# A change to a kernel

A Trainium2 kernel in raw Bass. Each change is traced through the code before it is run; then its result is given, and at the end why.

## The inputs

From the reference program:

~~~python
D_MODEL = 1024
BATCH = 1
SEQ = 1024
DEPTH = 1
DEC_BATCH = 8
DEC_SEQ = 8
PAST_LEN = 2048
PAGE_SIZE = 128
N_Q_HEADS = 8
N_KV_HEADS = 2
HEAD_DIM = 64
WINDOW = 128
ATTN_BLOCK = 128
N_MLSTM_HEADS = 4
MLSTM_HEAD_DIM = 128
MLSTM_CHUNK = 64
N_GROUPS = 4
EXPERTS_PER_GROUP = 8
N_EXPERTS = N_GROUPS * EXPERTS_PER_GROUP
TOP_K = 2
D_EXPERT = 512
MOE_BLOCK = 128
EPS = 1e-6
NEG_INF = -1e30
ATTN_Q_W = N_Q_HEADS * HEAD_DIM
ATTN_KV_W = N_KV_HEADS * HEAD_DIM
MLSTM_W = N_MLSTM_HEADS * MLSTM_HEAD_DIM
SPLITS = [ATTN_Q_W, ATTN_KV_W, ATTN_KV_W, MLSTM_W, MLSTM_W, MLSTM_W, MLSTM_W, N_MLSTM_HEADS, N_MLSTM_HEADS, D_MODEL, D_MODEL]
D_IN_PROJ = sum(SPLITS)
kernel_name = "hybrid_swa_mlstm_hmoe_step"
_drawn_inputs = setup_inputs
def setup_inputs(seed: int = 0) -> dict:
    key = jax.random.key(seed)
    ks = jax.random.split(key, 32)
    f32 = jnp.float32
    L = DEPTH
    H, dm = N_MLSTM_HEADS, MLSTM_HEAD_DIM
    w_buf = min(WINDOW, PAST_LEN)
    def nrm(k, shape, scale):
        return jax.random.normal(k, shape, f32) * scale
    return {
        "x_prompt": nrm(ks[0], (BATCH, SEQ, D_MODEL), 1.0),
        "x_sample": nrm(ks[1], (DEC_BATCH, DEC_SEQ, D_MODEL), 1.0),
        "cache_k": nrm(ks[2], (L, DEC_BATCH, w_buf, N_KV_HEADS, HEAD_DIM), 1.0),
        "cache_v": nrm(ks[3], (L, DEC_BATCH, w_buf, N_KV_HEADS, HEAD_DIM), 1.0),
        "state_C": nrm(ks[4], (L, DEC_BATCH, H, dm, dm), 0.1),
        "state_n": nrm(ks[5], (L, DEC_BATCH, H, dm), 0.1),
        "state_m": nrm(ks[6], (L, DEC_BATCH, H), 1.0),
        "attn_norm_w": 1.0 + nrm(ks[7], (L, D_MODEL), 0.02),
        "w_in": nrm(ks[8], (L, D_MODEL, D_IN_PROJ), D_MODEL ** -0.5),
        "q_norm_w": 1.0 + nrm(ks[9], (L, HEAD_DIM), 0.02),
        "k_norm_w": 1.0 + nrm(ks[10], (L, HEAD_DIM), 0.02),
        "attn_sinks": nrm(ks[11], (L, N_Q_HEADS), 0.5),
        "mlstm_i_bias": nrm(ks[12], (L, H), 0.1),
        "mlstm_f_bias": jnp.linspace(3.0, 6.0, H, dtype=f32)[None] + nrm(ks[13], (L, H), 0.1),
        "mlstm_norm_w": 1.0 + nrm(ks[14], (L, MLSTM_W), 0.02),
        "w_proj_attn": nrm(ks[15], (L, ATTN_Q_W, D_MODEL), ATTN_Q_W ** -0.5),
        "w_proj_mlstm": nrm(ks[16], (L, MLSTM_W, D_MODEL), MLSTM_W ** -0.5),
        "w_out": nrm(ks[17], (L, D_MODEL, D_MODEL), D_MODEL ** -0.5),
        "ffn_norm_w": 1.0 + nrm(ks[18], (L, D_MODEL), 0.02),
        "w_router_group": nrm(ks[19], (L, D_MODEL, N_GROUPS), D_MODEL ** -0.5),
        "b_router_group": nrm(ks[20], (L, N_GROUPS), 0.01),
        "w_router_expert": nrm(ks[21], (L, D_MODEL, N_EXPERTS), D_MODEL ** -0.5),
        "b_router_expert": nrm(ks[22], (L, N_EXPERTS), 0.01),
        "w_gate_e": nrm(ks[23], (L, N_EXPERTS, D_MODEL, D_EXPERT), D_MODEL ** -0.5),
        "w_up_e": nrm(ks[24], (L, N_EXPERTS, D_MODEL, D_EXPERT), D_MODEL ** -0.5),
        "w_down_e": nrm(ks[25], (L, N_EXPERTS, D_EXPERT, D_MODEL), D_EXPERT ** -0.5),
    }
def setup_inputs(seed=0):
    import zlib
    import numpy as np
    out = dict(_drawn_inputs(seed))
    spreads = {}
    factors = {'b_router_expert': 2.808}
    for name, (base, spread) in spreads.items():
        noise = np.random.default_rng([zlib.crc32(name.encode()), seed]).standard_normal(out[name].shape)
        drawn = base * np.exp(spread * noise) if base else spread * noise
        out[name] = jnp.asarray(drawn.astype(out[name].dtype))
    for name, factor in factors.items():
        out[name] = (out[name] * factor).astype(out[name].dtype)
    return out
~~~

## The kernel

This version passes the check below. Parts that the changes do not touch are left out, as marked.

~~~python
from contextlib import ExitStack, contextmanager
from dataclasses import dataclass
from typing import Callable
import concourse.bass as bass
import numpy as np
from concourse import mybir
F32 = mybir.dt.float32
F32R = mybir.dt.float32r
I32 = mybir.dt.int32
BF16 = mybir.dt.bfloat16
U32 = mybir.dt.uint32
ALU = mybir.AluOpType
ACT = mybir.ActivationFunctionType
AX = mybir.AxisListType
P = 128
# ... lines 16 to 18 left out
TS = 64
SB, ST = 8, 8
T = TP + TS
NT = TP // P
# ... lines 23 to 38 left out
NE = NG * EPG
FE = 512
SLOTS = 96
# ... lines 42 to 78 left out
def project(nc, a, S):
    with ExitStack() as ctx:
# ... lines 81 to 110 left out
        banks += [ctx.enter_context(nc.psum_tensor(f"pj{b}", [P, 512], F32)) for b in range(3, 8)]
# ... lines 112 to 117 left out
        w_hi_ready, w_lo_ready = ([sem(f"w_{n}_ready{v}") for v in range(2)] for n in ("hi", "lo"))
# ... lines 119 to 138 left out
        with nc.Block() as block:
# ... lines 140 to 173 left out
            def _(sp):
# ... lines 175 to 229 left out
            def _(act):
# ... lines 231 to 299 left out
            def _(pool):
# ... lines 301 to 319 left out
            def _(dve):
# ... lines 321 to 337 left out
                def feat_lo(t, r):
                    dve.wait_ge(f_hi_ready, t + 1)
                    if t == NT:
                        for ks in (slice(0, KD - 1), slice(KD - 1, KD)):
                            dve.tensor_tensor(f_side(ks)[:, :, TS:P], f_tile[t % 2][:, ks, 0:TS], feat(f_hi, t, r)[:, ks].bitcast(F32), ALU.subtract)
                    dve.tensor_tensor(feat(f_lo, t, r), f_tile[t % 2][:, :, 0:r], feat(f_hi, t, r).bitcast(F32), ALU.subtract).then_inc(f_lo_ready, 1)
                def split_lo(n):
                    cc, v = n // 2, n % 2
                    w = width[n != 0]
                    dve.wait_ge(w_hi_ready[v], cc + 1)
                    dve.tensor_tensor(w_lo[v][:, :, 0:w], w_ring[v][:, :, 0:w], w_hi[v][:, :, 0:w].bitcast(F32), ALU.subtract).then_inc(w_lo_ready[v], 1)
# ... lines 349 to 359 left out
                def max_rows():
                    dve.wait_ge(ln_ready, 1)
                    rows.link(dve.scalar_tensor_tensor(r_f[:], r_f[:], 0.0, r_x[:], ALU.min, ALU.subtract))
# ... lines 363 to 372 left out
                def difference_rows():
                    dve.wait_ge(ms_ready, NT + 8)
                    rows.link(dve.tensor_tensor(gates[0:H, :], r_i[:], r_b[:], ALU.subtract))
                    rows.link(dve.tensor_tensor(r_i[:], r_b[:], r_m[:], ALU.subtract))
# ... lines 377 to 382 left out
                    rows.link(dve.tensor_tensor(d_last[:], b_last[:], m_last[:], ALU.subtract))
# ... lines 384 to 400 left out
                for t in range(NT + 1):
# ... lines 402 to 404 left out
                    if t == 1:
                        split_lo(0)
                    if t in (5, 7):
                        evacuate(dve, 1, dve.tensor_copy, 0, only=t - 4)
                    if t == 7:
                        split_lo(1)
                feat_lo(NT, TS)
                for n in range(NCH):
# ... lines 413 to 416 left out
                    if n < NCH - 2:
                        split_lo(n + 2)
# ... lines 419 to 427 left out
                    if n == NCH - 2:
                        for j in range(2):
                            dve.wait_ge(wg_hi_ready, j + 1)
                            dve.tensor_tensor(S["wg_lo"][j][:], S["wg"][j][:], S["wg_hi"][j][:].bitcast(F32), ALU.subtract).then_inc(wg_lo_ready, 1)
                gate_columns()
            @block.tensor
            def _(pe):
                pe.wait_ge(ms_ready, 6)
                def product(cc, v, t, w=CW):
# ... lines 437 to 447 left out
                    for k in range(KD):
                        hi, lo = (f[:, k, t * P:t * P + r] for f in (f_hi, f_lo))
                        pe.matmul(banks[b][:r, :w], hi, w_hi[v][:, k, 0:w], start=(k == 0), stop=False)
                        pe.matmul(banks[b][:r, :w], hi, w_lo[v][:, k, 0:w], start=False, stop=False)
                        ins = pe.matmul(banks[b][:r, :w], lo, w_hi[v][:, k, 0:w], start=False, stop=(k == KD - 1))
# ... lines 453 to 494 left out
                for c, (o, w) in enumerate(GCH[:FIRST_PIECES]):
                    pe.wait_ge(free[c], 3 * (NCH // 2 - 1) + 4)
                    for k in range(KD):
                        hi, lo = f_hi[:, k, o:o + w], f_lo[:, k, o:o + w]
                        pe.matmul(banks[c][:, 0:w], S["wg_hi"][0][:, k, :], hi, start=(k == 0), stop=False)
                        pe.matmul(banks[c][:, 0:w], S["wg_hi"][0][:, k, :], lo, start=False, stop=False)
                        pe.matmul(banks[c][:, 0:w], S["wg_lo"][0][:, k, :], hi, start=False, stop=(k == KD - 1))
# ... lines 502 to 509 left out
    for base, step, cm in ((WIN, -1, 1), (0, 1, -1)):
# ... lines 511 to 528 left out
def mix_prompt(nc, a, S):
    with ExitStack() as ctx:
# ... lines 531 to 542 left out
        w0_raw, w0_lo, w0_hi = (S["w_proj0"][n] for n in ("raw", "lo", "hi"))
        x_hi, x_lo, mixed = S["x_hi"], S["x_lo"], S["mixed"][:].rearrange("p (k t) -> p k t", k=KD)
# ... lines 545 to 558 left out
        e_sb = [sb(f"gate{c}", [P, n]) for c, (_, n) in enumerate(GCH)]
        wg, wg_hi, wg_lo = S["wg"], S["wg_hi"], S["wg_lo"]
        names = """pool_own pool_head dve_own dve_head sq_ready ssq_ready2 rs_ready V1_ready qkn_ready
# ... lines 562 to 565 left out
            w0_loaded w0_hi_ready x_hi_ready""".split()
# ... lines 567 to 570 left out
        wg_loaded, wg_hi_ready, wg_lo_ready = ([sem(f"mp_wg_{n}{j}") for j in range(2)] for n in ("loaded", "hi_ready", "lo_ready"))
# ... lines 572 to 588 left out
        with nc.Block() as block:
            @block.sync
            def _(sp):
# ... lines 592 to 635 left out
            def _(pool):
# ... lines 637 to 656 left out
            def _(act):
# ... lines 658 to 666 left out
                def x_hi_part(part, i):
                    o, n = MERGE_COLS[part]
                    act.copy(x_hi[:, 4 * i:4 * i + 4, o:o + n], mixed[:, 4 * i:4 * i + 4, o:o + n]).then_inc(s["x_hi_ready"], 1)
                def split(t, j):
                    act.wait_ge(wg_loaded[j], 16 * t)
                    act.copy(wg_hi[j][:], wg[j][:]).then_inc(wg_hi_ready[j], 1)
# ... lines 673 to 678 left out
                def tile(t, u, tt, next_head):
# ... lines 680 to 690 left out
                    for kv in range(HKV):
                        if kv and not at(t, 0):
                            split(t, 1)
# ... lines 694 to 707 left out
                    if not at(t, NT - 1):
                        split(t + 1, 0)
# ... lines 710 to 733 left out
            def _(dve):
# ... lines 735 to 737 left out
                def split(t, j):
                    dve.wait_ge(wg_hi_ready[j], t)
                    dve.tensor_tensor(wg_lo[j][:], wg[j][:], wg_hi[j][:].bitcast(F32), ALU.subtract).then_inc(wg_lo_ready[j], 1)
# ... lines 741 to 756 left out
                def x_lo_part(part, i):
                    o, n = MERGE_COLS[part]
                    dve.wait_ge(s["x_hi_ready"], 2 * part + i + 1)
                    dve.tensor_tensor(x_lo[:, 4 * i:4 * i + 4, o:o + n], mixed[:, 4 * i:4 * i + 4, o:o + n],
                                      x_hi[:, 4 * i:4 * i + 4, o:o + n].bitcast(F32), ALU.subtract)
# ... lines 762 to 765 left out
                def tile(t, u, tt, next_head):
# ... lines 767 to 777 left out
                    for kv, X in enumerate((XA, XB)):
# ... lines 779 to 786 left out
                        own.link(dve.tensor_tensor(dsink[:, hs], S["sink"][:, hs], mx[:, hs], ALU.subtract))
# ... lines 788 to 793 left out
                    if not at(t, 0):
                        split(t, 1)
                    dve.wait_ge(s["esink_ready"], t + 1)
                    own.link(dve.tensor_tensor(den[:], den[:], esink[:], ALU.add))
                    own.link(dve.reciprocal(rden[:], den[:]))
# ... lines 799 to 809 left out
                    own.link(dve.reciprocal(d4[:], d4[:]))
# ... lines 811 to 830 left out
                    if not at(t, NT - 1):
                        new_state()
                        split(t + 1, 0)
                        gated_h()
                    else:
                        dve.wait_ge(s["w0_hi_ready"], 1)
                        dve.tensor_tensor(w0_lo[:], w0_raw[:], w0_hi[:].bitcast(F32), ALU.subtract)
# ... lines 838 to 847 left out
            def _(pe):
                I = S["ident"]
                def give(t, j, c, halfway=None):
# ... lines 851 to 856 left out
                    for k in range(KD):
                        if halfway is not None and k == KD // 2:
                            halfway()
                        hi, lo = S["f_hi"][:, k, o:o + w], S["f_lo"][:, k, o:o + w]
                        pe.matmul(bank, wg_hi[j][:, k, :], hi, start=(k == 0), stop=False)
                        pe.matmul(bank, wg_hi[j][:, k, :], lo, start=False, stop=False)
                        ins = pe.matmul(bank, wg_lo[j][:, k, :], hi, start=False, stop=(k == KD - 1))
# ... lines 864 to 878 left out
                def tile(t, u, tt, _):
# ... lines 880 to 946 left out
def sample_and_merge(nc, a, S, R):
    NK = WIN + TS
    with ExitStack() as ctx:
# ... lines 950 to 982 left out
        w_raw = [S["w_proj0"]["raw"], S["w_ring1_raw"]]
        w_lo, w_hi = ([S["w_proj0"][n], at(f"g_w_{n}1", [P, KD, P], dt, S["room_at"] + TILE * (2 + i))]
                      for i, n, dt in ((0, "lo", F32R), (1, "hi", F32R)))
# ... lines 986 to 992 left out
        mixed, x_lo, x_hi = S["mixed"][:].rearrange("p (k t) -> p k t", k=KD), S["x_lo"], S["x_hi"]
# ... lines 994 to 1001 left out
        R.last_gate, R.last_bank = gate[2], MB
        names = """pt_loaded cb_loaded kc_loaded vc_loaded C_loaded n_loaded nT_full n_ready n_turned n_out_ready outs pool_own dve_own numbers_ready ids_ready sq_ready ssq_ready rs_ready qkn_ready V1_ready mT_full qkT_full kcT_full kcT_ready
# ... lines 1004 to 1006 left out
            x_hi_ready x_lo_ready w_hi_ready w_lo_ready a_full a_taken m_full m_taken gate_own merged""".split()
# ... lines 1008 to 1013 left out
        with nc.Block() as block:
            @block.sync
            def _(sp):
# ... lines 1017 to 1020 left out
                def load_gates(m):
                    f, _, o, n, _ = unit(m)
# ... lines 1023 to 1080 left out
            def _(pool):
# ... lines 1082 to 1104 left out
            def _(act):
                def x_split(i):
                    k, o, n = PARTS[i]
                    if i >= 6:
                        act.wait_ge(s[("attnT_ready", "hT_ready")[i - 6]], 1)
                    act.copy(x_hi[:, k:k + 4, o:o + n], mixed[:, k:k + 4, o:o + n]).then_inc(s["x_hi_ready"], 1)
# ... lines 1111 to 1149 left out
                x_split(4)
# ... lines 1151 to 1154 left out
                x_split(5)
# ... lines 1156 to 1165 left out
                x_split(6)
                w_split(8)
                x_split(7)
# ... lines 1169 to 1181 left out
            def _(dve):
                own = Own(dve, s["dve_own"])
                L = own.link
                def x_split(i):
                    k, o, n = PARTS[i]
                    dve.wait_ge(s["x_hi_ready"], i - 3)
                    dve.tensor_tensor(x_lo[:, k:k + 4, o:o + n], mixed[:, k:k + 4, o:o + n], x_hi[:, k:k + 4, o:o + n].bitcast(F32), ALU.subtract).then_inc(s["x_lo_ready"], 1)
                def w_split(n):
                    dve.wait_ge(s["w_hi_ready"], n)
                    dve.tensor_tensor(w_lo[slot(n)][:], w_raw[slot(n)][:], w_hi[slot(n)][:].bitcast(F32), ALU.subtract).then_inc(s["w_lo_ready"], 1)
                def join(m):
                    f, _, o, n, _ = unit(m)
# ... lines 1194 to 1280 left out
                L(dve.tensor_tensor(pair(dsink[:]), sink, pair(mx[:]), ALU.subtract))
# ... lines 1282 to 1288 left out
                L(dve.reciprocal(den[:], den[:]))
                x_split(4)
# ... lines 1291 to 1294 left out
                x_split(5)
# ... lines 1296 to 1303 left out
                L(dve.reciprocal(d4[:], d4[:]))
# ... lines 1305 to 1312 left out
                def update(b):
                    X = update_banks(b)
# ... lines 1315 to 1342 left out
                x_split(6)
# ... lines 1344 to 1350 left out
                x_split(7)
                join(15)
                w_split(9)
                for m in range(FIRST_UNITS, UNITS):
# ... lines 1355 to 1358 left out
                    if m == UNITS - 5:
                        dve.wait_ge(s["m0_hi_ready"], 1)
                        dve.tensor_tensor(R.m0_lo[:], merged0[:, 0, :, :], R.m0_hi[:].bitcast(F32), ALU.subtract)
                    elif UNITS - 5 < m < UNITS - 1:
# ... lines 1363 to 1365 left out
                        dve.tensor_tensor(R.w_out_lo[:, k, :], R.w_out[:, k, :], R.w_out_hi[:, k, :].bitcast(F32), ALU.subtract)
            @block.tensor
            def _(pe):
                I = S["ident"]
                halves = [slice(0, DH), slice(DH, P)]
                def merge(m):
                    _, n, o, w, part = unit(m)
                    if n:
                        pe.wait_ge(s["w_lo_ready"], n)
                    for i, (bank, name) in enumerate(((AB, "a"), (MB, "m"))):
                        if part > 3:
                            pe.wait_ge(s["x_lo_ready"], part + i - 4)
                        if m:
                            pe.wait_ge(s[name + "_taken"], m)
                        for k in range(4 * i, 4 * i + 4):
                            hi, lo = x_hi[:, k, o:o + w], x_lo[:, k, o:o + w]
                            pe.matmul(bank[:, 0:w], w_hi[slot(n)][:, k, :], hi, start=(k % 4 == 0), stop=False)
                            pe.matmul(bank[:, 0:w], w_hi[slot(n)][:, k, :], lo, start=False, stop=False)
                            ins = pe.matmul(bank[:, 0:w], w_lo[slot(n)][:, k, :], hi, start=False, stop=(k % 4 == 3))
# ... lines 1385 to 1461 left out
                def update(b):
# ... lines 1463 to 1465 left out
                    X = update_banks(b)
# ... lines 1467 to 1507 left out
def route(nc, a, S, R, room, banks, sem, first_gate_hi):
    sb = lambda n, s, dt=F32: room.place("r_" + n, s, dt)
    Y, (XT, LG, RK) = banks[0:2], banks[2:]
# ... lines 1511 to 1513 left out
    m_hi, m_lo = ([nc.alloc_sbuf_tensor_at(f"r_merged_{n}{u}", [P, KD, P], F32R, offset=m_at + 4 * KD * P * (2 * i + u)) for u in range(2)]
                  for i, n in enumerate(("hi", "lo")))
# ... lines 1516 to 1530 left out
    both, before = sb("both", [P, NT + 1, NE]), sb("before", [P, NT + 2, NE])
    upper = nc.alloc_sbuf_tensor_at("upper", [P, P], F32, offset=R.spare_at + 4 * KD * (NG + NE))
    cnt, nb, incl, start, home = (sb(n, [P, NE]) for n in ("count", "n_extra", "incl", "extra_row", "home_row"))
    NX = -(-T // SLOTS) - 1
    limits = sb("block_limits", [P, NX])
    NR, MAIN = NT + 1, NT - 1
    pick = junk[:, 0:2 * NR * NE].rearrange("p (j t e) -> p j t e", j=2, e=NE)
    rank, home_row, extra, dest = (sb(n, [P, 2 * NR]) for n in ("rank", "home_of", "extra_of", "dest_f"))
# ... lines 1539 to 1541 left out
    p1, p2, png, pdm, pgs, pgh, pw = (sb("pair_" + n, [P, 2]) for n in ("m1", "m2", "neg_gmax", "m2_m1", "g_sum", "pick", "sum"))
# ... lines 1543 to 1548 left out
    names = """small_loaded m_hi_ready m_ready w_hi_ready w_lo_ready y_full x2_ready ssq_ready rs_ready pool_own dve_own dve_once xh_ready
        xt_full xhT_ready lg_full ng_ready gexp_ready dm_ready d_exp_ready tile_done ranks_full s_hot_ready
        pair_done counts_full home_full home_ready idx_ready consts xn_stored""".split()
    s = {n: sem("r_" + n) for n in names}
    last_scaled, last_joined = sem("r_last_scaled"), sem("r_last_joined")
    R.y_full, R.rows_known, R.last_known = s["y_full"], sem("r_rows_known"), sem("r_last_known")
    R.ordered, order_own = sem("r_ordered"), sem("r_order_own")
    R.row_of = R.dest[:].bitcast(U32)
    def choices_in_order(dve):
        own = Own(dve, order_own)
        L = own.link
        low_row, high_row, swap = rank[:, 0:NR], rank[:, NR:], extra[:, 0:NR]
        w, moved = [R.weight[:, :, j] for j in range(2)], [home_row[:, j * NR:(j + 1) * NR] for j in range(2)]
# ... lines 1562 to 1567 left out
        dve.tensor_tensor(w[0], w[0], moved[0], ALU.subtract)
        L(dve.tensor_tensor(w[1], w[1], moved[1], ALU.subtract))
        dve.tensor_tensor(w[0], w[0], moved[1], ALU.add)
        dve.tensor_tensor(w[1], w[1], moved[0], ALU.add)
        first_of_last, to_end, late = gs[:], m1[:], home_row[:, 0:NR]
# ... lines 1573 to 1580 left out
    R.choices_in_order = choices_in_order
# ... lines 1582 to 1592 left out
    def on_sync(sp):
# ... lines 1594 to 1620 left out
        sp.wait_ge(R.rows_known, 1)
        load_expert(sp, a, R, 1, 1, (2,))
    def on_gpsimd(pool):
# ... lines 1624 to 1637 left out
        c.link(pool.tensor_copy(home[:], iota_i[:, 0:NE]))
# ... lines 1639 to 1657 left out
    def on_scalar(act):
# ... lines 1659 to 1667 left out
        def exps(t, r):
# ... lines 1669 to 1671 left out
            act.activation(dm[:r], dm[:r], ACT.Exp).then_inc(s["d_exp_ready"], 1)
# ... lines 1673 to 1684 left out
        act.wait_ge(s["ng_ready"], MAIN + 1)
        for i in range(2):
            ins = act.activation(ge2[:, i], lg2[:, i, 0:NG], ACT.Exp, bias=png[:, i:i + 1], accum_out=pgs[:, i:i + 1])
        ins.then_inc(s["gexp_ready"], 1)
        act.wait_ge(s["dm_ready"], MAIN + 1)
        act.activation(pdm[:], pdm[:], ACT.Exp).then_inc(s["d_exp_ready"], 1)
    def on_vector(dve):
        K = 22
        def stationary(t):
            r = tile_rows(t)
            dve.wait_ge(s["m_hi_ready"], t)
            dve.tensor_tensor(m_lo[t % 2][:, :, 0:r], merged(t, r), m_hi[t % 2][:, :, 0:r].bitcast(F32), ALU.subtract).then_inc(s["m_ready"], 1)
        def row_of(ap, t, r):
            return ap[:r, NT] if r == TS else ap[:r, bass.ds(t, 1)].rearrange("p o e -> p (o e)")
        def residual(t, u, r, between=lambda: None):
            x2 = row_of(R.x2, t, r)
            dve.wait_ge(x_loaded[t], 16)
            dve.wait_ge(s["y_full"], t + 1)
            dve.tensor_tensor(x2, x2, Y[u][:r, :], ALU.add).then_inc(s["x2_ready"], 1)
            if t + 2 <= NT:
                stationary(t + 2)
            between()
            dve.wait_ge(s["rs_ready"], t + 1)
            dve.wait_ge(s["xn_stored"], t + 1)
            dve.scalar_tensor_tensor(by_k(xh[u][:r]), by_k(x2), rs[:r, 0:1], ffn_w[:r], ALU.mult, ALU.mult).then_inc(s["xh_ready"], 1)
# ... lines 1710 to 1712 left out
        def choose(t, r):
# ... lines 1714 to 1725 left out
            L(dve.tensor_scalar(ghot[:r], ghot[:r], 1.0, -NEG, ALU.subtract, ALU.mult))
# ... lines 1727 to 1735 left out
            dve.tensor_tensor(dm[:r], m2[:r], m1[:r], ALU.subtract).then_inc(s["dm_ready"], 1)
# ... lines 1737 to 1741 left out
            w1, w2 = (R.weight[:r, NT, j:j + 1] if r == TS else R.weight[:r, bass.ds(t, 1), j:j + 1].rearrange("p o e -> p (o e)") for j in range(2))
            dve.wait_ge(s["d_exp_ready"], t + 1)
            L(dve.scalar_tensor_tensor(m1[:r], dm[:r], 1.0, gs[:r], ALU.add, ALU.mult))
            L(dve.reciprocal(w1, m1[:r]))
# ... lines 1746 to 1748 left out
        def step(t, u, r):
            residual(t, u, r)
# ... lines 1751 to 1760 left out
        for i, k in enumerate(LATE_K):
            dve.wait_ge(s["w_hi_ready"], i + 1)
            dve.tensor_tensor(w_lo[:, k, :], w_out[:, k, :], w_hi[:, k, :].bitcast(F32), ALU.subtract).then_inc(s["w_lo_ready"], 1)
        stationary(1)
        dve.wait_ge(s["small_loaded"], 16 * 5)
        dve.wait_ge(s["consts"], 13)
        residual(0, 0, P)
        turned(0, 0, P)
        for t in range(1, NT):
            step(t, t % 2, P)
        once = Own(dve, s["dve_once"])
        L = once.link
        def ranks(banks, t0, nt):
            counted = banks[:, 0:nt * NE].rearrange("p (t e) -> p t e", e=NE)
            for j in range(2):
                L(dve.tensor_tensor(pick[:, j, t0:t0 + nt], counted, hot[:, j, t0:t0 + nt], ALU.mult))
            L(dve.reduce_sum(by_choice(rank)[:, :, t0:t0 + nt], pick[:, :, t0:t0 + nt], axis=AX.X))
        def one_hots(t0, nt):
            for j in range(2):
                ins = dve.tensor_tensor(s_hot[:, j * NR + t0:j * NR + t0 + nt], bc(by_choice(rank)[:, j, t0:t0 + nt], 2, SLOTS),
                                        bc(row[:, 0:SLOTS], 1, nt), ALU.is_equal)
                L(ins)
            dve.sem_inc(s["s_hot_ready"], 1)
        def tokens(t0, nt):
            for j in range(2):
                L(dve.tensor_tensor(hot_tok[:, j, t0:t0 + nt], hot[:, j, t0:t0 + nt], bc(tok[:, t0:t0 + nt], 2, NE), ALU.mult))
        def looked_up(dst, rows, t0, nt):
# ... lines 1788 to 1799 stand in the diff
        L(dve.tensor_tensor(lg2[:, 0], LG[:, 0:NG + NE], bias[:], ALU.add))
        L(dve.tensor_tensor(lg2[:TS, 1], LG[:TS, 64:64 + NG + NE], bias[:TS], ALU.add))
        g, e3 = lg2[:, :, 0:NG], lg2[:, :, NG:].rearrange("p t (g e) -> p t g e", g=NG)
        L(dve.reduce_max(p1[:], g, axis=AX.X))
        dve.tensor_scalar(png[:], p1[:], -1.0, None, ALU.mult).then_inc(s["ng_ready"], 1)
        L(dve.tensor_tensor(pghot[:], g, bc(p1[:], 2, NG), ALU.is_equal))
        L(dve.tensor_tensor(pghot[:], pghot[:], bc(rev[:, 0:NG], 1, 2), ALU.mult))
        L(dve.reduce_max(pgh[:], pghot[:], axis=AX.X))
        L(dve.tensor_tensor(pghot[:], pghot[:], bc(pgh[:], 2, NG), ALU.is_equal))
        L(dve.tensor_scalar(pghot[:], pghot[:], 1.0, -NEG, ALU.subtract, ALU.mult))
        for i in range(2):
            ins = dve.tensor_tensor(pem[:, i].rearrange("p (g e) -> p g e", g=NG), e3[:, i], bc(pghot[:, i], 2, EPG), ALU.add)
        L(ins)
        for j, m in enumerate((p1, p2)):
            h = hot[:, j, MAIN:NR]
            L(dve.reduce_max(m[:], pem[:], axis=AX.X))
            L(dve.tensor_tensor(psc[:], pem[:], bc(m[:], 2, NE), ALU.is_equal))
            L(dve.tensor_tensor(psc[:], psc[:], bc(rev[:], 1, 2), ALU.mult))
            L(dve.reduce_max(pgh[:], psc[:], axis=AX.X))
            L(dve.tensor_tensor(h, psc[:], bc(pgh[:], 2, NE), ALU.is_equal))
            if j == 0:
                L(dve.scalar_tensor_tensor(pem[:], h, 2 * NEG, pem[:], ALU.mult, ALU.add))
        dve.tensor_tensor(pdm[:], p2[:], p1[:], ALU.subtract).then_inc(s["dm_ready"], 1)
        L(dve.memset(hot[TS:P, :, NT, :], 0.0))
        L(dve.tensor_tensor(both[:, MAIN:NR], hot[:, 0, MAIN:NR], hot[:, 1, MAIN:NR], ALU.add))
        L(dve.tensor_tensor(before[:, NT], before[:, MAIN], both[:, MAIN], ALU.add))
# ... lines 1826 to 1836 stand in the diff
        counted = XT[:, 2 * NE:3 * NE]
        L(dve.tensor_tensor(over, bc(counted, 2, NX), bc(limits[:], 1, NE), ALU.is_gt))
        L(dve.reduce_sum(nb[:], over, axis=AX.X))
        dve.wait_ge(s["home_full"], 1)
        dve.tensor_copy(R.token_of[:, 0:NE], Y[1][:SLOTS, 0:NE]).then_inc(s["home_ready"], 1)
        L(dve.memset(start[:], 1.0))
        L(dve.tensor_tensor_scan(incl[:], start[:], nb[:], 0.0, ALU.mult, ALU.add))
# ... lines 1844 to 1849 stand in the diff
        L(dve.scalar_tensor_tensor(dest[:], rank[:], SLOTS - 0.5, extra[:], ALU.is_gt, ALU.mult))
# ... lines 1851 to 1856 stand in the diff
                if k in LATE_K:
                    pe.wait_ge(s["w_lo_ready"], n - len(EARLY_K) + 1)
                hi, lo = R.m0_hi[:, k, :], R.m0_lo[:, k, :]
                for half in range(2):
                    cols = slice(512 * half, 512 * half + 512)
                    pe.matmul(Y[0][:, cols], hi, w_hi[:, k, cols], start=(n == 0), stop=False)
                    pe.matmul(Y[0][:, cols], hi, w_lo[:, k, cols], start=False, stop=False)
                    ins = pe.matmul(Y[0][:, cols], lo, w_hi[:, k, cols], start=False, stop=(n == KD - 1))
            ins.then_inc(s["y_full"], 1)
        def product(t, u, r, half):
            if half == 0:
                pe.wait_ge(s["m_ready"], t + 1)
            cols = slice(512 * half, 512 * half + 512)
            for k in range(KD):
                hi, lo = m_hi[u][:, k, 0:r], m_lo[u][:, k, 0:r]
                pe.matmul(Y[u][:r, cols], hi, w_hi[:, k, cols], start=(k == 0), stop=False)
                pe.matmul(Y[u][:r, cols], hi, w_lo[:, k, cols], start=False, stop=False)
                ins = pe.matmul(Y[u][:r, cols], lo, w_hi[:, k, cols], start=False, stop=(k == KD - 1))
            if half:
                ins.then_inc(s["y_full"], 1)
        def turn(t, u, r):
            pe.wait_ge(s["xh_ready"], t + 1)
# ... lines 1879 to 1892 left out
        with pe.Fori(0, NT // 2 - 1) as tt:
            for u in range(2):
                step(2 * tt + u + 1, 1 - u, P)
        step(NT - 1, 1, P)
        step(NT, 0, TS)
        def count(bank, t0, nt):
            n, tiles = nt * NE, slice(t0, t0 + nt)
            pe.matmul(bank[:, 0:n], upper[:], both[:, tiles].rearrange("p t e -> p (t e)"), start=True, stop=False)
            return pe.matmul(bank[:, 0:n], S["ones"][:], before[:, tiles].rearrange("p t e -> p (t e)"), start=False, stop=True)
        def home_rows(tiles, first, last):
            for t in tiles:
                for j in range(2):
                    ins = pe.matmul(Y[1][:SLOTS, 0:NE], s_hot[:, j * NR + t, :], hot_tok[:, j, t, :],
                                    start=(first and t == 0 and j == 0), stop=(last and t == NT and j == 1))
            return ins
        def spare_products(n):
            for _ in range(n):
                pe.matmul(LG[:SLOTS, P:4 * P], R.first_hi[:, 0, 0:SLOTS], R.first_hi[:, 0, P:4 * P], start=True, stop=True)
        R.spare_products = spare_products
        pe.wait_ge(s["tile_done"], MAIN)
        count(RK, 0, MAIN).then_inc(s["ranks_full"], 1)
        turn(NT, 0, TS)
# ... lines 1915 to 1925 stand in the diff
    return Programs(on_sync, on_gpsimd, on_scalar, on_vector, on_tensor)
def load_piece(sp, a, R, e, u, i, j):
    name, half = ("w_gate_e", "w_up_e", "w_down_e")[i], (KD, KD, FE // P)[i] // 2
    rows = slice(half * j, half * j + half)
    src = a[name][0, bass.ds(e, 1)].rearrange("o (p k) c -> p (o k) c", p=P)
    sp.dma_start(R.w[u][i][:, rows, :], src[:, rows, :]).then_inc(R.w_loaded[u][i][j], 16)
def load_expert(sp, a, R, e, u, parts=(0, 1, 2)):
    for i in parts:
        for j in range(2):
            load_piece(sp, a, R, e, u, i, j)
def experts(nc, a, S, R, room, banks, sem):
    C, KF = KD * SLOTS, FE // P
    X, HT, Up, Y, Gt = banks[0], banks[1][:, 0:512], banks[1][:, 512:1024], banks[2], banks[3:]
    ring = [room.place(f"e_w_hi{n}", [P, PIECE], F32R) for n in range(4)]
    h_hi, h_lo = (room.place(f"e_hT_{n}", [P, KF, SLOTS], F32R) for n in ("hi", "lo"))
    idx = R.idx
    GATE, UP, DOWN = range(3)
    used = 0
    def place(name, shape, dt=F32):
        nonlocal used
        used += 4 * int(np.prod(shape[1:]))
        assert used <= 4 * KD * T
# ... lines 1948 to 1950 left out
    x_hi, x_lo = ([place(f"x_{n}{u}", [P, KD, SLOTS], F32R) for u in range(2)] for n in ("hi", "lo"))
    silu, h = place("silu", [SLOTS, FE]), place("h", [SLOTS, FE])
    low = [[nc.alloc_sbuf_tensor_at(f"e_w_lo{u}{i}", [P, PIECE * 2], F32R, offset=R.w_at[u][i]) for i in range(3)] for u in range(2)]
    NR, NX = NT + 1, MAXB - NE
# ... lines 1955 to 1970 left out
    names = """idx_ready idx_seen xT_full x_hi_ready x_lo_ready silu_ready h_ready hT_full h_hi_ready h_lo_ready
        y_act extra_own label_own numbers_ready choice_ready choice_full experts_known labels_ready""".split()
    s = {n: sem("e_" + n) for n in names}
    xb_loaded, stored = R.xb_loaded, [sem(f"e_stored{u}") for u in range(2)]
    R.numbers_ready = s["numbers_ready"]
# ... lines 1976 to 1979 left out
    hi_ready, lo_ready, done = ([sem(f"e_{n}_{i}") for i in ("gate", "up", "down")] for n in ("w_hi_ready", "w_lo_ready", "done"))
    def raw(i, u, j):
        half = (KD, KD, KF)[i] // 2
        return R.w[u][i][:, half * j:half * j + half, :]
    def lo(i, u, j):
        return low[u][i][:, PIECE * j:PIECE * (j + 1)].rearrange("p (k c) -> p k c", k=(KD, KD, KF)[i] // 2)
    def hi(i, step, j):
        n = 2 * ((i == DOWN) ^ step) + j
        return ring[n][:].rearrange("p (k c) -> p k c", k=(KD, KD, KF)[i] // 2)
# ... lines 1989 to 1992 left out
    x_psum = X[:, :].rearrange("p (h c) -> p h c", h=2)[:, :, 0:C // 2]
    LAB = HT[:, KF * SLOTS:KF * SLOTS + 4 * NX]
    def on_sync(sp):
# ... lines 1996 to 2000 left out
        def load(b, u, e, before):
            again(GATE, b, u, e)
# ... lines 2003 to 2014 left out
        with sp.Fori(0, more - (NE // 2 - 2)) as tt:
            for u in range(2):
                before, e = expert_of(2 * tt + u), expert_of(2 * tt + u + 1)
                load(2 * tt + NE - 2 + u, u, e, before)
        sp.wait_ge(done[DOWN], 4 * more)
        load_expert(sp, a, R, expert_of(2 * more + 1 - first), 1, (DOWN,))
        for t in range(NR):
            sp.wait_ge(second_added, t + 1)
            dst = a["y_sample"].rearrange("b t d -> (b t) d") if t == NT else a["y_prompt"][0, t * P:(t + 1) * P, :]
            sp.dma_start(dst, R.x2[:tile_rows(t), t, :]).then_inc(y_stored, 16)
        sp.wait_ge(y_stored, 16 * NR)
    def on_gpsimd(pool):
        def gather(b, u):
            pool.tensor_copy(idx[u][:], R.token_of[:, bass.ds(b, 1)]).then_inc(s["idx_ready"], 1)
            pool.wait_ge(s["idx_ready"], b - 1)
            pool.sem_inc(s["idx_seen"], 1)
            pool.indirect_dma_start(xb[u][:], None, a["xh2"], bass.IndirectOffsetOnAxis(ap=idx[u][:, 0:1], axis=0)).then_inc(xb_loaded[u], 16)
        own = Own(pool, s["extra_own"])
        L = own.link
        def numbers():
            L(pool.iota(iota_i[:], pattern=[[1, SLOTS]], base=0, channel_multiplier=0))
# ... lines 2036 to 2048 stand in the diff
            pool.wait_ge(s["xT_full"], b - 1)
            gather(b, b % 2)
        pool.wait_ge(s["labels_ready"], 1)
        more = pairs_after_first(pool)
        with pool.Fori(2, more) as tt:
            for u in range(2):
                pool.wait_ge(s["xT_full"], 2 * tt + 1 + u)
                pool.wait_ge(s["xT_full"], 1)
                gather(2 * tt + 2 + u, u)
        def gather_rows(n):
            blocks = a["expert_rows"][0:(MAXB + n) * SLOTS, :]
            for t in range(NR):
                r = tile_rows(t)
                pool.indirect_dma_start(rows[n][t][:r], None, blocks,
                                        bass.IndirectOffsetOnAxis(ap=R.row_of[:r, n * NR + t:n * NR + t + 1], axis=0)).then_inc(rows_loaded[n][t], 16)
        pool.wait_ge(R.ordered, 1)
        pool.wait_ge(s["xT_full"], 2 * more + 2)
        pool.sem_inc(s["idx_seen"], 1)
        pool.wait_ge(done[UP], 4 * more + 2)
        pool.sem_inc(s["idx_seen"], 1)
        pool.wait_ge(stored[1], 16 * more)
# ... lines 2070 to 2078 left out
    R.first_hi, R.first_hi_ready = hi(GATE, 0, 0), hi_ready[GATE]
    def first_gate_hi(act):
        for j in range(2):
            act.wait_ge(R.w_loaded[0][GATE][j], 16)
            act.copy(hi(GATE, 0, j), raw(GATE, 0, j)).then_inc(hi_ready[GATE], 1)
    def on_scalar(act):
        def split(i, b, u, tt, j, step, last):
            act.wait_ge(R.w_loaded[u][i][j], 16 * tt + 16)
            if last is not None:
                act.wait_ge(done[last[0]], 2 * last[1] + j + 1)
            act.copy(hi(i, step, j), raw(i, u, j)).then_inc(hi_ready[i], 1)
        def x_split(b, u):
            act.wait_ge(s["xT_full"], b + 1)
            act.copy(x_hi[u][:].rearrange("p (h k) t -> p h (k t)", h=2), x_psum).then_inc(s["x_hi_ready"], 1)
# ... lines 2093 to 2097 left out
        def activate(b, u, first=False):
            act.wait_ge(done[GATE], 2 * b + 2)
# ... lines 2100 to 2102 left out
        def down_out(b, u, tt, last=False):
            act.wait_ge(done[DOWN], 2 * b + 2)
            act.wait_ge(stored[u], 16 * tt)
            act.copy(yb[u][:], Y[:SLOTS, :]).then_inc(s["y_act"], 1)
# ... lines 2107 to 2109 left out
        def step(b, u, tt, before, end=False):
            p, first = b - 1, isinstance(b, int)
            split(GATE, b, u, tt, 0, u, None if first else (DOWN, b - 2))
            if not first:
                down_out(b - 2, u, tt - 1)
            split(GATE, b, u, tt, 1, u, None if first else (DOWN, b - 2))
            split(DOWN, p, 1 - u, before, 0, u, (UP, p))
            h_split(p, first)
            split(DOWN, p, 1 - u, before, 1, u, (UP, p))
            if not end:
                x_split(b + 1, 1 - u)
            for j in range(2):
                split(UP, b, u, tt, j, u, (GATE, b))
            activate(b, u)
        x_split(0, 0)
        for j in range(2):
            split(UP, 0, 0, 0, j, 0, (GATE, 0))
        x_split(1, 1)
        activate(0, 0, True)
        act.wait_ge(R.ordered, 1)
        step(1, 1, 0, 0)
        more = pairs_after_first(act)
        with act.Fori(1, more) as tt:
            step(2 * tt, 0, tt, tt - 1)
            step(2 * tt + 1, 1, tt, tt)
        end = 2 * more + 1
        step(end - 1, 0, more, more - 1)
        step(end, 1, more, more, True)
        down_out(end - 1, 0, more)
        for j in range(2):
# ... lines 2140 to 2153 stand in the diff
                              h_hi[:].rearrange("p k t -> p (k t)").bitcast(F32), ALU.subtract).then_inc(s["h_lo_ready"], 1)
        def hidden(b):
            dve.wait_ge(s["silu_ready"], b + 1)
            dve.wait_ge(done[UP], 2 * b + 2)
            dve.tensor_tensor(h[:], silu[:], Up[:SLOTS, :], ALU.mult).then_inc(s["h_ready"], 1)
        def step(b, u, piece=None, taken=None, end=False):
            p = b - 1
            split(GATE, b, u, 0, u)
            if taken is not None:
                taken()
            hidden(p)
            split(GATE, b, u, 1, u)
            if piece is not None:
                piece()
            h_split(p)
            for j in range(2):
                split(DOWN, p, 1 - u, j, u)
            if not end:
# ... lines 2172 to 2179 stand in the diff
            split(UP, 0, 0, j, 0)
        x_split(1, 1)
        own = Own(dve, s["label_own"])
        L = own.link
        def choice(j):
            v = slice(j * NR, (j + 1) * NR)
            dve.wait_ge(s["numbers_ready"], 1)
            if j:
                dve.wait_ge(s["choice_full"], j)
            dve.tensor_tensor(s_hot[:], bc(slot[:, v], 2, SLOTS), bc(row[:], 1, NR), ALU.is_equal)
            L(dve.tensor_tensor(b_tok[:, :, 0:NX], bc(blk[:, v], 2, NX), bc(row[:, NE:MAXB], 1, NR), ALU.is_equal))
            L(dve.tensor_tensor(b_tok[:, :, NX:], b_tok[:, :, 0:NX], bc(row[:, 0:NR], 2, NX), ALU.mult))
            L(dve.tensor_tensor(b_tok[:, :, 0:NX], b_tok[:, :, 0:NX], bc(pid, 2, NX), ALU.mult))
            dve.sem_inc(s["choice_ready"], 1)
        def labels_taken():
            dve.wait_ge(s["choice_full"], 2)
            L(dve.tensor_copy(label[:], LAB[:SLOTS, 0:2 * NX]))
            L(dve.tensor_tensor(label[:], label[:], LAB[:SLOTS, 2 * NX:4 * NX], ALU.add))
        def labels_out():
            dve.scalar_tensor_tensor(R.token_of[:, NE:MAXB], label[:, NX:], float(P), label[:, 0:NX], ALU.mult, ALU.add).then_inc(s["labels_ready"], 1)
        def experts_out():
            L(dve.tensor_tensor(cmp[:], bc(R.incl[0:1, :], 1, NX), bc(row[0:1, 0:NX], 2, NE), ALU.is_le))
# ... lines 2202 to 2215 left out
        step(end, 1, end=True)
        split(DOWN, end, 1, 0, 1)
        hidden(end)
        h_split(end)
        split(DOWN, end, 1, 1, 1)
        for t in range(NR):
            r = tile_rows(t)
            dve.wait_ge(rows_loaded[0][t], 16)
            dve.scalar_tensor_tensor(R.x2[:r, t, :], rows[0][t][:r], R.weight[:r, t, 0:1], R.x2[:r, t, :], ALU.mult, ALU.add).then_inc(first_added, 1)
        dve.wait_ge(first_added, NR)
        for t in range(NR):
            r = tile_rows(t)
            dve.wait_ge(rows_loaded[1][t], 16)
            dve.scalar_tensor_tensor(R.x2[:r, t, :], rows[1][t][:r], R.weight[:r, t, 1:2], R.x2[:r, t, :], ALU.mult, ALU.add).then_inc(second_added, 1)
    def on_tensor(pe):
        def turn(b, u, tt, first=False):
            pe.wait_ge(xb_loaded[u], 16 * tt + 16)
            if not first:
                pe.wait_ge(s["x_lo_ready"], b)
# ... lines 2235 to 2238 left out
        def hidden(i, b, u, j, bank):
            if i == GATE and j == 0:
                pe.wait_ge(s["x_lo_ready"], b + 1)
            pe.wait_ge(lo_ready[i], 2 * b + j + 1)
            w_hi, w_lo = hi(i, u, j), lo(i, u, j)
            for n in range(KD // 2):
                k = KD // 2 * j + n
                pe.matmul(bank[:SLOTS, :], x_hi[u][:, k, :], w_hi[:, n, :], start=(k == 0), stop=False)
                pe.matmul(bank[:SLOTS, :], x_hi[u][:, k, :], w_lo[:, n, :], start=False, stop=False)
                ins = pe.matmul(bank[:SLOTS, :], x_lo[u][:, k, :], w_hi[:, n, :], start=False, stop=(k == KD - 1))
# ... lines 2249 to 2254 left out
        def down(b, u, step, first=False):
# ... lines 2256 to 2258 left out
            for j in range(2):
                pe.wait_ge(lo_ready[DOWN], 2 * b + j + 1)
                w_hi, w_lo = hi(DOWN, step, j), lo(DOWN, u, j)
                for n in range(KF // 2):
                    f = KF // 2 * j + n
                    for half in range(2):
                        cols = slice(512 * half, 512 * half + 512)
                        pe.matmul(Y[:SLOTS, cols], h_hi[:, f, :], w_hi[:, n, cols], start=(f == 0), stop=False)
                        pe.matmul(Y[:SLOTS, cols], h_hi[:, f, :], w_lo[:, n, cols], start=False, stop=False)
                        ins = pe.matmul(Y[:SLOTS, cols], h_lo[:, f, :], w_hi[:, n, cols], start=False, stop=(f == KF - 1))
# ... lines 2269 to 2274 left out
        def step(b, u, tt, next_tt, first=False, choice=None):
            hidden(GATE, b, u, 0, Gt[u])
            turn_hidden(b - 1)
            hidden(GATE, b, u, 1, Gt[u])
# ... lines 2279 to 2286 left out
        R.spare_products(7)
        for j in range(2):
            hidden(GATE, 0, 0, j, Gt[0])
# ... lines 2290 to 2293 left out
        step(2, 0, 1, 1, choice=0)
        step(3, 1, 1, 2, choice=1)
# ... lines 2296 to 2304 left out
def route_and_experts(nc, a, S, R):
    with ExitStack() as ctx:
        sem = ctx.enter_context(stage_semaphores(nc))
        work, work_at = S["placed"](ctx, "work_room", [P, WORK // 4])
        banks = [ctx.enter_context(nc.psum_tensor(n, [P, c], F32)) for n, c in
# ... lines 2310 to 2312 left out
        with nc.Block() as block:
            @block.sync
            def _(sp):
# ... lines 2316 to 2318 left out
            def _(pool):
# ... lines 2320 to 2322 left out
            def _(act):
# ... lines 2324 to 2326 left out
            def _(dve):
# ... lines 2328 to 2330 left out
            def _(pe):
# ... lines 2332 to 2345 left out
def build(nc, a):
# ... lines 2347 to 2351 left out
    with ExitStack() as ctx:
        ctx.enter_context(nc.allow_non_contiguous_dma(reason="small vectors and edge columns"))
        S = {"ident": alloc(ctx, "ident", [P, P]), "ones": alloc(ctx, "ones", [P, P]),
             "minus_half": alloc(ctx, "minus_half", [P, 16]), "eps": alloc(ctx, "eps", [P, 16]),
             "placed": placed, "left": []}
# ... lines 2357 to 2363 left out
        S["x_hi"], S["x_lo"] = (nc.alloc_sbuf_tensor_at(f"mixed_{n}", [P, KD, T], F32R, offset=at) for n, at in (("hi", S["featT_at"]), ("lo", mixed_at)))
        S["w_proj0"] = {}
        R = Routing()
        R.x2, S["room_at"] = placed(ctx, "x2", [P, NT + 1, D])
        for i, n, dt in ((0, "raw", F32), (0, "lo", F32R), (1, "hi", F32R)):
            S["w_proj0"][n] = nc.alloc_sbuf_tensor_at(f"w_proj0_{n}", [P, KD, P], dt, offset=S["room_at"] + 4 * KD * P * i)
        S["first_proj_tile"] = nc.alloc_sbuf_tensor_at("first_proj_tile", [P, CTOK], F32, offset=S["room_at"])
        R.merged0 = nc.alloc_sbuf_tensor_at("merged0", [P, 5, KD, P], F32, offset=S["room_at"] + 16 * D)
        R.w_out = nc.alloc_sbuf_tensor_at("w_out", [P, KD, D], F32, offset=f_lo_at)
        R.spare_at = f_lo_at + 4 * KD * D
        R.w_out_loaded = [nc.alloc_semaphore(name=f"w_out_loaded{k}") for k in range(KD)]
        for i, name in enumerate(("attnT", "hT")):
            S[name] = mixed[:, 4 * i * T:4 * (i + 1) * T].rearrange("p (k t) -> p k t", k=4)
        with ExitStack() as mixers:
# ... lines 2378 to 2394 left out
            R.w_out_hi, R.w_out_lo = (nc.alloc_sbuf_tensor_at(f"w_out_{n}", [P, KD, D], F32R, offset=o) for n, o in (("hi", R.w_hi_at), ("lo", f_lo_at)))
            at = R.w_hi_at + 4 * KD * D + 16 * KD * P
            R.m0_hi, R.m0_lo = (nc.alloc_sbuf_tensor_at(f"first_merged_{n}", [P, KD, P], F32R, offset=at + 4 * KD * P * i) for i, n in ((1, "hi"), (0, "lo")))
            sample_and_merge(nc, a, S, R)
        R.weight = alloc(ctx, "token_weights", [P, NT + 1, 2])
        R.dest = alloc(ctx, "token_rows", [P, 2 * (NT + 1)], I32)
        R.token_of = alloc(ctx, "token_of_slot", [SLOTS, MAXB + 2], I32)
        R.block_expert = alloc(ctx, "block_expert", [1, MAXB - NE + AHEAD], I32)
        R.last_block = alloc(ctx, "last_block", [1, 1], I32)
        R.incl = alloc(ctx, "extra_blocks_before", [1, NE])
        R.idx = [alloc(ctx, f"idx{u}", [SLOTS, 1], U32) for u in range(2)]
        R.xb = [nc.alloc_sbuf_tensor_at(f"x_rows{u}", [SLOTS, D], F32, offset=S["featT_at"] + 4 * D * u) for u in range(2)]
        R.xb_loaded = [nc.alloc_semaphore(name=f"x_rows_loaded{u}") for u in range(2)]
# ... lines 2408 to 2411 left out
        R.w = [[mixed[:, i * half:(i + 1) * half].rearrange("p (k c) -> p k c", k=KD) for i in range(2)],
               [w_gate, w_up]]
        R.w_at = [[mixed_at, mixed_at + 4 * half, w_out_at], [gate_at, up_at, w_out_at + 4 * half]]
        for u in range(2):
            R.w[u].append(R.w_out[:, u * KD // 2:(u + 1) * KD // 2, :])
        R.w_loaded = [[[nc.alloc_semaphore(name=f"w_loaded{u}{i}{j}") for j in range(2)] for i in range(3)] for u in range(2)]
        route_and_experts(nc, a, S, R)
def kernel(**inputs):
# ... lines 2420 to 2432 left out
    return tuple(r.results[0][name] for name, _ in OUTS)
~~~

## The check

Each version is built for the chip and then run in the instruction-level simulator with its race detector on. The run must end, and the outputs must be finite and agree with the reference within bounds. A version can fail by a data race, a semaphore race, a deadlock, NaN or inf, wrong values, a read of memory that it has not written, or a refusal by the build. The simulator fills memory that was never written with NaN and refuses most reads of bytes that still belong to an earlier tile.

## Change 1, to the kernel above

~~~diff
--- before.py
+++ after.py
@@ -1788,12 +1788,9 @@
             for j in range(2):
                 L(dve.tensor_tensor(pick[:, j, t0:t0 + nt], bc(rows[:], 1, nt), hot[:, j, t0:t0 + nt], ALU.mult))
             L(dve.reduce_sum(by_choice(dst)[:, :, t0:t0 + nt], pick[:, :, t0:t0 + nt], axis=AX.X))
-        def first_ranks():
-            looked_up(home_row, home, 0, MAIN)
-            dve.wait_ge(s["ranks_full"], 1)
-            ranks(RK, 0, MAIN)
-        residual(NT, 0, TS, first_ranks)
-        tokens(0, MAIN)
+        residual(NT, 0, TS, lambda: tokens(0, MAIN))
+        dve.wait_ge(s["ranks_full"], 1)
+        ranks(RK, 0, MAIN)
         turned(NT, 0, TS)
         one_hots(0, MAIN)
         dve.wait_ge(s["lg_full"], NR)
@@ -1826,11 +1823,6 @@
         L(dve.tensor_tensor(before[:, NR], before[:, NT], both[:, NT], ALU.add))
         dve.sem_inc(s["pair_done"], 1)
         tokens(MAIN, 2)
-        looked_up(home_row, home, MAIN, 2)
-        dve.wait_ge(s["d_exp_ready"], MAIN + 1)
-        L(dve.scalar_tensor_tensor(pw[:], pdm[:], 1.0, pgs[:], ALU.add, ALU.mult))
-        L(dve.reciprocal(R.weight[:, MAIN:NR, 0], pw[:]))
-        L(dve.tensor_tensor(R.weight[:, MAIN:NR, 1], R.weight[:, MAIN:NR, 0], pdm[:], ALU.mult))
         dve.wait_ge(s["counts_full"], 1)
         ranks(XT, MAIN, 2)
         one_hots(MAIN, 2)
@@ -1844,6 +1836,8 @@
         dve.tensor_copy(R.incl[:], incl[0:1, :])
         L(dve.tensor_tensor(start[:], incl[:], nb[:], ALU.subtract))
         dve.tensor_scalar(R.last_block[:], incl[0:1, NE - 1:NE], float(NE - 5), None, ALU.add).then_inc(R.last_known, 1)
+        R.first_gate_lo(dve)
+        looked_up(home_row, home, 0, NR)
         L(dve.tensor_tensor(start[:], start[:], rev[:], ALU.add))
         L(dve.tensor_scalar(start[:], start[:], 1.0, float(SLOTS), ALU.subtract, ALU.mult))
         looked_up(extra, start, 0, NR)
@@ -1851,6 +1845,11 @@
         L(dve.tensor_tensor(dest[:], dest[:], rank[:], ALU.add))
         L(dve.tensor_tensor(dest[:], dest[:], home_row[:], ALU.add))
         dve.tensor_copy(R.dest[:], dest[:]).then_inc(R.rows_known, 1)
+        R.first_rows_lo(dve)
+        dve.wait_ge(s["d_exp_ready"], MAIN + 1)
+        L(dve.scalar_tensor_tensor(pw[:], pdm[:], 1.0, pgs[:], ALU.add, ALU.mult))
+        L(dve.reciprocal(R.weight[:, MAIN:NR, 0], pw[:]))
+        L(dve.tensor_tensor(R.weight[:, MAIN:NR, 1], R.weight[:, MAIN:NR, 0], pdm[:], ALU.mult))
     def on_tensor(pe):
         def first_product():
             for n, k in enumerate(EARLY_K + LATE_K):
@@ -1915,11 +1914,13 @@
         logits(NT, TS, 64)
         pe.wait_ge(s["s_hot_ready"], 1)
         home_rows(range(MAIN), True, False)
+        pe.wait_ge(R.first_hi_ready, 1)
+        for _ in range(4):
+            pe.matmul(Y[0][:SLOTS, 0:3 * P], R.first_hi[:, 0, 0:SLOTS], R.first_hi[:, 0, P:4 * P], start=True, stop=True)
         pe.wait_ge(s["pair_done"], 1)
         count(XT, MAIN, 2)
         pe.matmul(XT[:, 2 * NE:3 * NE], S["ones"][:], before[:, NR], start=True, stop=True).then_inc(s["counts_full"], 1)
-        pe.wait_ge(R.first_hi_ready, 1)
-        spare_products(10)
+        spare_products(4)
         pe.wait_ge(s["s_hot_ready"], 2)
         home_rows(range(MAIN, NR), False, True).then_inc(s["home_full"], 1)
         spare_products(24)
@@ -2036,13 +2037,13 @@
             L(pool.tensor_copy(row[:], iota_i[:]))
             L(pool.iota(iota_i[:, 0:NR], pattern=[[0, NR]], base=0, channel_multiplier=1))
             L(pool.tensor_copy(pid, iota_i[:, 0:NR]))
+            pool.wait_ge(R.rows_known, 1)
             L(pool.tensor_copy(dest_f[:], R.dest[:]))
             L(pool.tensor_scalar(blk, dest_f[:], 1.0 / SLOTS, 0.5 / SLOTS - 0.5, ALU.mult, ALU.add))
             L(pool.tensor_scalar(blk, blk, 1.5 * 2.0 ** 23, None, ALU.add))
             L(pool.tensor_scalar(blk, blk, -1.5 * 2.0 ** 23, None, ALU.add))
             L(pool.tensor_scalar(slot[:], blk, -float(SLOTS), None, ALU.mult))
             L(pool.tensor_tensor(slot[:], slot[:], dest_f[:], ALU.add))
-        pool.wait_ge(R.rows_known, 1)
         numbers()
         pool.sem_inc(s["numbers_ready"], 1)
         for b in range(2, 6):
@@ -2140,14 +2141,20 @@
             split(DOWN, end, 1, more, j, 1, (DOWN, end - 1))
         h_split(end)
         down_out(end, 1, more, True)
+    def split_lo(dve, i, b, u, j, step):
+        dve.wait_ge(hi_ready[i], 2 * b + j + 1)
+        dve.tensor_tensor(lo(i, u, j), raw(i, u, j), hi(i, step, j).bitcast(F32), ALU.subtract).then_inc(lo_ready[i], 1)
+    def x_split_lo(dve, b, u):
+        dve.wait_ge(s["x_hi_ready"], b + 1)
+        dve.tensor_tensor(x_lo[u][:].rearrange("p (h k) t -> p h (k t)", h=2), x_psum,
+                          x_hi[u][:].rearrange("p (h k) t -> p h (k t)", h=2).bitcast(F32), ALU.subtract).then_inc(s["x_lo_ready"], 1)
+    R.first_gate_lo = lambda dve: split_lo(dve, GATE, 0, 0, 0, 0)
+    R.first_rows_lo = lambda dve: x_split_lo(dve, 0, 0)
     def on_vector(dve):
         def split(i, b, u, j, step):
-            dve.wait_ge(hi_ready[i], 2 * b + j + 1)
-            dve.tensor_tensor(lo(i, u, j), raw(i, u, j), hi(i, step, j).bitcast(F32), ALU.subtract).then_inc(lo_ready[i], 1)
+            split_lo(dve, i, b, u, j, step)
         def x_split(b, u):
-            dve.wait_ge(s["x_hi_ready"], b + 1)
-            dve.tensor_tensor(x_lo[u][:].rearrange("p (h k) t -> p h (k t)", h=2), x_psum,
-                              x_hi[u][:].rearrange("p (h k) t -> p h (k t)", h=2).bitcast(F32), ALU.subtract).then_inc(s["x_lo_ready"], 1)
+            x_split_lo(dve, b, u)
         def h_split(b):
             dve.wait_ge(s["h_hi_ready"], b + 1)
             dve.tensor_tensor(h_lo[:].rearrange("p k t -> p (k t)"), HT[:, 0:KF * SLOTS],
@@ -2172,8 +2179,6 @@
                 x_split(b + 1, 1 - u)
             for j in range(2):
                 split(UP, b, u, j, u)
-        split(GATE, 0, 0, 0, 0)
-        x_split(0, 0)
         split(GATE, 0, 0, 1, 0)
         R.choices_in_order(dve)
         for j in range(2):
~~~

### Trace

1. Hunks, in order.
- `first_ranks` goes. `tokens(0, MAIN)` moves inside `residual(NT, 0, TS, ...)`, and `ranks(RK, 0, MAIN)` follows the residual.
- The pair weights and `looked_up(home_row, home, MAIN, 2)` leave the middle section.
- `R.first_gate_lo(dve)` and one `looked_up(home_row, home, 0, NR)` come after `R.last_known`.
- `R.first_rows_lo(dve)` and the pair weights come after `R.rows_known`.
- PE: the `R.first_hi_ready` wait moves before `pair_done`, with four new matmuls into `Y[0][:SLOTS, 0:3 * P]`. `spare_products(10)` becomes 4.
- Pool: the `rows_known` wait moves inside `numbers()`, before the read of `R.dest`.
- `split_lo` and `x_split_lo` become shared helpers, and the first two calls leave the experts' `on_vector`.

2. `tokens(0, MAIN)` writes `hot_tok[:, j, 0:7]` from `hot` and `tok`. Tiles 0 to 6 of `hot` were written by `step(NT-1, ...)` and earlier, and `tok` is a constant, covered if it is among those that `wait_ge(s["consts"], 13)` counts. Could `hot_tok` share bytes with something still live inside the residual? Before the change it was written between `residual` and `turned`, while `xh[0]` was being turned by PE, so an overlap with `xh[0]` would already have raced. The placement lines are left out, so overlap with the other `xh` slot or with ACT scratch cannot be excluded from the print. It remains a small risk.

3. `ranks` waits `ranks_full >= 1`, given by `count(RK, 0, MAIN)`. PE issues that before `turn(NT, 0, TS)`, whose wait is `xh_ready >= NT + 1`. The residual supplies `xh_ready` without needing `ranks_full`, so no cycle forms. `pick` lives in `junk`; the old code used it while ACT could be computing the last tile's statistic, and the new code uses it after `rs_ready`, a later and safer point. `one_hots(0, MAIN)` still follows the linked `reduce_sum` into `rank`.

4. Is `home_row` complete at its read? The old pair covered tiles 0..6 and 7..8. The new call covers 0..8 at once, with `nt` = 9 and `pick` holding 2·9·32 = 576 columns, exactly its size. `hot` for tiles 7 and 8 was written in the pair section, and partitions 64..127 of tile 8 by `memset(hot[TS:P, :, NT, :], 0.0)`. The reader, `L(... dest[:], dest[:], home_row[:] ...)`, comes later and every writer is under `L`. The next lookup reuses `pick` only after the linked reduce.

5. Pair weights: `pw` needs `pdm` and `pgs`. ACT writes `pgs` by `accum_out`, then `pdm` with `d_exp_ready`; DVE waits `MAIN + 1`, now later. Printed DVE lines between touch neither. The first consumer is `choices_in_order`, later on DVE and after linked writes. Does anyone take `rows_known` to mean that weights exist? SP uses it for a weight load and Pool reads `R.dest`; `gather_rows` waits `R.ordered`. No such consumer is printed.

6. New matmuls into `Y[0]`: output is 96 partitions by 384 fp32, 1536 bytes, within one 2 KiB bank. The last reader of `Y[0]` is `dve.tensor_tensor(x2, x2, Y[u][:r, :], ALU.add)` with t = 8, u = 0. DVE's `xh_ready` 9 comes after `wait_ge(s["rs_ready"], t + 1)`, which depends on `x2_ready`, incremented by that add on completion. PE passes `turn(NT, ...)` only then, so no WAR race and no collision.
The open accumulation group sits in `Y[1]`, from `home_rows(range(MAIN), True, False)`. Does `start=True` on `Y[0]` clear its bits? The Trainium skill's PSUM page confines a clear to the 2 KiB bank of the output, and `Y[1]` is another tensor of whole 512-column halves. The group survives. `LG` would have been wrong here, since DVE still reads it; the four `spare_products` on `LG` remain after `pair_done`, after the linked `lg2` adds.

7. PE now waits `first_hi_ready >= 1` before `pair_done`. ACT gives it in `first_gate_hi`; its call position is left out. At the latest it follows `dm_ready` `MAIN + 1`. DVE produces `ng_ready` and that `dm_ready` from `lg_full` `NR`, which PE signalled before this point, and needs nothing further from PE. The load under it feeds `w_loaded[0][GATE][0]`; SP's `rows_known` wait comes at its end, and the old PE wait already preceded `home_full`. No deadlock wherever the call stands among those lines.

8. `R.first_gate_lo`: `split_lo(dve, GATE, 0, 0, 0, 0)` waits `hi_ready[GATE] >= 1`, then overwrites raw piece 0 in place with the low part. ACT's copy of that piece is complete at that count, and piece 1 occupies other bytes. `hi(GATE, 0, 0)` is `ring[0]`, being read by PE's spare matmuls; both are reads. `lo_ready[GATE]` gets 1 here and 2 from the remaining `split(GATE, 0, 0, 1, 0)`. The attribute is looked up while the block is traced, as `R.first_hi` is; the definition stands in the body of `experts`.

9. `R.first_rows_lo` waits `x_hi_ready >= 1`. Chain: ACT `x_split(0, 0)` waits `xT_full` 1, PE's first turn waits `xb_loaded[0]` 16, and Pool's first gather needs the home rows. Can any link require DVE work now placed after this wait? That work is the pair weights, `split(GATE, 0, 0, 1, 0)`, `R.ordered` and the DVE steps that follow them. The weights carry no increment besides the private link counter. The others already followed the old `x_split(0, 0)`. Pool's `rows_known` and SP's are already given. ACT has no printed wait on a later DVE item before its `x_split(0, 0)`. No cycle.
`X` is `banks[0]`, the old `Y[0]`; the transposes follow the spare matmuls on PE, and the DVE read follows ACT's completed read. A later turn waits `x_lo_ready >= b`, so PE cannot touch `X` during it.

10. Earlier `x_lo_ready` 1 and `lo_ready` 1 let PE begin `hidden(GATE, 0, 0, 0, Gt[0])` while DVE is still on the weights. `Gt[0]` comes from `banks[3:]`, formerly `LG`. DVE's last `LG` reads were the linked `lg2` adds, and the `RK` reads ended earlier; weights read SBUF only. No bank is shared. `x_lo[0]` comes from `place`, while `pw`, `pdm`, `pgs` come from `sb` in the room; `R.weight` is separately allocated.

11. Pool `numbers()`: the iotas and copies into `iota_i`, `row`, `pid` now run before `rows_known`. Could their bytes hold route data that DVE uses until that signal? The placements at 1955 to 1970 are left out. ACT already writes `x_hi[0]` from `place` with no wait on `rows_known`, and the printed DVE operands between `home_ready` and `rows_known` are `sb` tiles. `dest_f` still reads `R.dest` after the wait. Readers of `row` wait `numbers_ready`. Nothing printed collides.

12. Weighing: arithmetic is reordered with the same operands, counts stay unique, and the moved waits close without a cycle. The riskiest new access is the PE write to `Y[0]`, closed by `pe.wait_ge(s["xh_ready"], t + 1)` in `turn(NT, ...)`. What remains is unseen aliasing for the early Pool tables and `hot_tok`, which would be a data race. The forecast is a pass.

Verdict before the run: it passes the check (chance of passing: 82 in 100).

### Result

The version passed the check. It also gave the right result on a Trainium2 chip.

## Why change 1 passed

A near version failed with a data race:

~~~text
PsumBankConflict: PSUM bank conflict (core 0): PE WRITE(logits_gate) and the earlier DVE READ(logits_gate) both use PSUM bank 6, partitions 0-31, and nothing orders them: the earlier instruction is DVE instruction #945 and engine PE is only synchronized with DVE instructions through #943.
Prior Instruction I-7855 : DVE TensorTensor wait:S[r_dve_once]>=8 out=[dt.float32@r_lg_pair_6347_set+36:[[72, 64], [1, 36]]] in=[dt.float32@logits_gate_set+64:[[512, 64], [1, 36]], dt.float32@r_b_router_6316_set:[[36, 64], [1, 36]]] op=AluOpType.add  update:S[r_dve_once]++1
[cut]
~~~

From that version to this one:

~~~diff
--- before.py
+++ after.py
@@ -1916,5 +1916,6 @@
         home_rows(range(MAIN), True, False)
         pe.wait_ge(R.first_hi_ready, 1)
-        spare_products(4)
+        for _ in range(4):
+            pe.matmul(Y[0][:SLOTS, 0:3 * P], R.first_hi[:, 0, 0:SLOTS], R.first_hi[:, 0, P:4 * P], start=True, stop=True)
         pe.wait_ge(s["pair_done"], 1)
         count(XT, MAIN, 2)
~~~

The easiest place to break is the four matmuls PE now issues after `pe.wait_ge(R.first_hi_ready, 1)` and before `pe.wait_ge(s["pair_done"], 1)`. At that point DVE may still be reading `LG` for `lg2`. `R.first_hi_ready` comes from ACT and orders nothing against those reads.

The passing version writes `Y[0][:SLOTS, 0:3 * P]`. The last DVE read of `Y[0]` is the residual add for tile 8, and PE is already behind it through `pe.wait_ge(s["xh_ready"], t + 1)` in `turn(NT, 0, TS)`. The open `home_rows` group is in `Y[1]`, so `start=True` on `Y[0]` clears none of its bits.

The near version called `spare_products(4)` there, which writes `LG[:SLOTS, P:4 * P]`. The message's DVE #945 reads `logits_gate_set+64` with 36 columns: the second add, `LG[:TS, 64:64 + NG + NE]`. The columns are disjoint (64 to 99 against 128 to 511), but both use bank 6. PE was synchronized with DVE only through #943. The rule comes from the message and the PSUM page: PSUM must be ordered by bank and quadrant, not by address. The `spare_products(4)` kept after `pair_done` is ordered by that wait.

The trace in hindsight. The forecast was right. Step 6 decided it: it moved from the `Y[0]` write to its last reader and the `xh_ready` wait, and said that `LG` "would have been wrong here", which the near run confirms.

Step 11 is false where it says the DVE operands between `home_ready` and `rows_known` "are `sb` tiles": `R.incl`, `R.last_block` and `R.dest` come from `alloc`, and `R.first_gate_lo` works on `R.w` and the ring.

Step 2 (`hot_tok` aliasing), step 7 (the place of `first_gate_hi`) and step 11 (the Pool tables) rested on left-out lines. In step 6 the link from `x2_ready` to `rs_ready` is also unprinted. The pass settles these doubts for this build and this check.

To carry over. When filler matmuls are moved ahead of a wait, find the last Vector and Scalar accesses to their destination bank and the waits that put PE behind them. Disjoint columns in the same bank and quadrant do not help.
